# Size and home pool of the two epsilon constant tiles, and the SBUF layout that follows from them

A Trainium2 kernel in Tile, reviewed for correctness before it was run.

## The reference

~~~python
import jax, jax.numpy as jnp
from jax import lax
import numpy as np
D_MODEL = 1024
BATCH = 1
SEQ = 512
DEPTH = 1
DEC_BATCH = 1
DEC_SEQ = 64
PAST_LEN = 256
CHUNK = 64
Q_BLOCK = 128
EPS = 1e-6
SSD_HEADS = 8
SSD_HEAD_DIM = 64
SSD_WIDTH = SSD_HEADS * SSD_HEAD_DIM
SSD_GROUPS = 2
D_STATE = 128
CONV_W = 4
CONV_DIM = SSD_WIDTH + 2 * SSD_GROUPS * D_STATE
MLA_HEADS = 8
QK_NOPE = 64
QK_ROPE = 32
V_HEAD = 64
Q_LORA = 256
KV_LORA = 128
MLA_WIDTH = MLA_HEADS * V_HEAD
ROPE_BASE = 10000.0
MIX_WIDTH = SSD_WIDTH + MLA_WIDTH
S_Z = SSD_WIDTH
S_XBC = S_Z + CONV_DIM
S_DT = S_XBC + SSD_HEADS
S_Q = S_DT + Q_LORA
IN_PROJ = S_Q + KV_LORA + QK_ROPE
D_FF = -(-(8 * D_MODEL) // (3 * 256)) * 256
kernel_name = "hybrid_ssd_mla_streaming_step"
def rmsnorm(x, w):
    xf = x.astype(jnp.float32)
    y = xf * lax.rsqrt(jnp.mean(xf * xf, axis=-1, keepdims=True) + EPS)
    return (y * w.astype(jnp.float32)).astype(x.dtype)
def rope_tables(pos):
    inv = 1.0 / (ROPE_BASE ** (jnp.arange(0, QK_ROPE, 2, dtype=jnp.float32) / QK_ROPE))
    ang = pos.astype(jnp.float32)[:, None] * inv[None, :]
    return jnp.cos(ang), jnp.sin(ang)
def apply_rope(x, cos, sin):
    x1, x2 = jnp.split(x.astype(jnp.float32), 2, axis=-1)
    return jnp.concatenate([x1 * cos - x2 * sin, x1 * sin + x2 * cos], axis=-1).astype(x.dtype)
def causal_conv(u, buf, w, b):
    T = u.shape[1]
    up = jnp.concatenate([buf.astype(u.dtype), u], axis=1)
    y = b
    for k in range(CONV_W):
        y = y + up[:, k:k + T] * w[k]
    return jax.nn.silu(y), up[:, -(CONV_W - 1):]
def ssd_scan(xh, dt, A, Bm, Cm, h0):
    b, T = xh.shape[:2]
    L = min(CHUNK, T)
    nc = T // L
    hg = SSD_HEADS // SSD_GROUPS
    f32 = jnp.float32
    def to_chunks(a):
        return jnp.moveaxis(a.reshape((b, nc, L) + a.shape[2:]), 1, 0)
    xc = to_chunks(xh.astype(f32).reshape(b, T, SSD_GROUPS, hg, SSD_HEAD_DIM))
    dtc = to_chunks(dt.reshape(b, T, SSD_GROUPS, hg))
    Bc = to_chunks(Bm.astype(f32))
    Cc = to_chunks(Cm.astype(f32))
    causal = jnp.tril(jnp.ones((L, L), dtype=bool))[None, :, :, None, None]
    A_g = A.reshape(SSD_GROUPS, hg)
    def step(h, inp):
        x, d, Bk, Ck = inp
        cum = jnp.cumsum(d * A_g, axis=1)
        seg = cum[:, :, None] - cum[:, None, :]
        decay = jnp.where(causal, jnp.exp(jnp.where(causal, seg, 0.0)), 0.0)
        cb = jnp.einsum('blgn,bsgn->blsg', Ck, Bk)
        wts = decay * cb[..., None] * d[:, None]
        y = jnp.einsum('blsgh,bsghp->blghp', wts, x)
        y = y + jnp.einsum('blgn,bghpn,blgh->blghp', Ck, h, jnp.exp(cum))
        last = cum[:, -1]
        w_end = jnp.exp(last[:, None] - cum) * d
        h_new = jnp.exp(last)[..., None, None] * h + jnp.einsum('blgh,blghp,blgn->bghpn', w_end, x, Bk)
        return h_new, y
    h_init = h0.astype(f32).reshape(b, SSD_GROUPS, hg, SSD_HEAD_DIM, D_STATE)
    hT, ys = lax.scan(step, h_init, (xc, dtc, Bc, Cc))
    y = jnp.moveaxis(ys, 0, 1).reshape(b, T, SSD_HEADS, SSD_HEAD_DIM)
    return y, hT.reshape(b, SSD_HEADS, SSD_HEAD_DIM, D_STATE).astype(h0.dtype)
def mla_attend(q_lat, q_rope, q_pos, keys_c, keys_r, k_pos):
    b, T = q_lat.shape[:2]
    qb = min(Q_BLOCK, T)
    nb = T // qb
    scale = (QK_NOPE + QK_ROPE) ** -0.5
    k_chunk = k_pos // CHUNK
    def block(args):
        ql, qr, qp = args
        s = (jnp.einsum('bqhl,bkl->bhqk', ql, keys_c, preferred_element_type=jnp.float32)
             + jnp.einsum('bqhr,bkr->bhqk', qr, keys_r, preferred_element_type=jnp.float32))
        mask = k_chunk[None, :] <= (qp // CHUNK)[:, None]
        s = jnp.where(mask, s * scale, -jnp.inf)
        pr = jax.nn.softmax(s, axis=-1).astype(keys_c.dtype)
        return jnp.einsum('bhqk,bkl->bqhl', pr, keys_c)
    def split(a):
        return jnp.moveaxis(a.reshape((b, nb, qb) + a.shape[2:]), 1, 0)
    out = lax.map(block, (split(q_lat), split(q_rope), q_pos.reshape(nb, qb)))
    return jnp.moveaxis(out, 0, 1).reshape(b, T, MLA_HEADS, KV_LORA)
def hybrid_layer(x, ckv_past, krope_past, ssm_h0, conv_buf, p):
    b, T, _ = x.shape
    P = ckv_past.shape[1]
    h = rmsnorm(x, p['norm_mix'])
    proj = h @ p['w_in']
    z = proj[..., :S_Z]
    xbc = proj[..., S_Z:S_XBC]
    dt_raw = proj[..., S_XBC:S_DT]
    cq = proj[..., S_DT:S_Q]
    ckv_raw = proj[..., S_Q:]
    xbc, conv_new = causal_conv(xbc, conv_buf, p['conv_w'], p['conv_b'])
    xs = xbc[..., :SSD_WIDTH]
    Bm = xbc[..., SSD_WIDTH:SSD_WIDTH + SSD_GROUPS * D_STATE].reshape(b, T, SSD_GROUPS, D_STATE)
    Cm = xbc[..., SSD_WIDTH + SSD_GROUPS * D_STATE:].reshape(b, T, SSD_GROUPS, D_STATE)
    dt = jax.nn.softplus(dt_raw.astype(jnp.float32) + p['dt_bias'].astype(jnp.float32))
    A = -jnp.exp(p['a_log'].astype(jnp.float32))
    xh = xs.reshape(b, T, SSD_HEADS, SSD_HEAD_DIM)
    y, h_new = ssd_scan(xh, dt, A, Bm, Cm, ssm_h0)
    y = y + p['d_skip'].astype(jnp.float32)[:, None] * xh.astype(jnp.float32)
    y = y.reshape(b, T, SSD_WIDTH) * jax.nn.silu(z.astype(jnp.float32))
    y_ssd = rmsnorm(y, p['ssd_norm']).astype(x.dtype)
    q_pos = P + jnp.arange(T)
    cos, sin = rope_tables(q_pos)
    q = (rmsnorm(cq, p['q_norm']) @ p['w_uq']).reshape(b, T, MLA_HEADS, QK_NOPE + QK_ROPE)
    q_nope = q[..., :QK_NOPE]
    q_rope = apply_rope(q[..., QK_NOPE:], cos[:, None], sin[:, None])
    c_kv = rmsnorm(ckv_raw[..., :KV_LORA], p['kv_norm'])
    k_rope = apply_rope(ckv_raw[..., KV_LORA:], cos, sin)
    q_lat = jnp.einsum('bthd,lhd->bthl', q_nope, p['w_uk'])
    keys_c = jnp.concatenate([ckv_past.astype(c_kv.dtype), c_kv], axis=1)
    keys_r = jnp.concatenate([krope_past.astype(k_rope.dtype), k_rope], axis=1)
    o_lat = mla_attend(q_lat, q_rope, q_pos, keys_c, keys_r, jnp.arange(P + T))
    o = jnp.einsum('bthl,lhd->bthd', o_lat, p['w_uv']).reshape(b, T, MLA_WIDTH)
    x = x + jnp.concatenate([y_ssd, o], axis=-1) @ p['w_out']
    hf = rmsnorm(x, p['norm_ffn'])
    x = x + (jax.nn.silu(hf @ p['w_gate']) * (hf @ p['w_up'])) @ p['w_down']
    return x, c_kv, k_rope, h_new, conv_new
def setup_inputs(seed: int = 0) -> dict:
    key = jax.random.key(seed)
    ks = jax.random.split(key, 32)
    f32 = jnp.float32
    nrm = lambda k, shape, s: jax.random.normal(k, shape, f32) * s
    gain = lambda k, shape: 1.0 + 0.02 * jax.random.normal(k, shape, f32)
    dt0 = jnp.exp(jax.random.uniform(ks[20], (DEPTH, SSD_HEADS), f32, np.log(1e-3), np.log(1e-1)))
    return {
        "x_prompt": jax.random.normal(ks[0], (BATCH, SEQ, D_MODEL), f32),
        "x_sample": jax.random.normal(ks[1], (DEC_BATCH, DEC_SEQ, D_MODEL), f32),
        "cache_mla_ckv": jax.random.normal(ks[2], (DEPTH, DEC_BATCH, PAST_LEN, KV_LORA), f32),
        "cache_mla_krope": jax.random.normal(ks[3], (DEPTH, DEC_BATCH, PAST_LEN, QK_ROPE), f32),
        "state_ssm": nrm(ks[4], (DEPTH, DEC_BATCH, SSD_HEADS, SSD_HEAD_DIM, D_STATE), 0.1),
        "state_conv": jax.random.normal(ks[5], (DEPTH, DEC_BATCH, CONV_W - 1, CONV_DIM), f32),
        "w_in": nrm(ks[6], (DEPTH, D_MODEL, IN_PROJ), D_MODEL ** -0.5),
        "w_uq": nrm(ks[7], (DEPTH, Q_LORA, MLA_HEADS * (QK_NOPE + QK_ROPE)), Q_LORA ** -0.5),
        "w_uk": nrm(ks[8], (DEPTH, KV_LORA, MLA_HEADS, QK_NOPE), KV_LORA ** -0.5),
        "w_uv": nrm(ks[9], (DEPTH, KV_LORA, MLA_HEADS, V_HEAD), KV_LORA ** -0.5),
        "w_out": nrm(ks[10], (DEPTH, MIX_WIDTH, D_MODEL), MIX_WIDTH ** -0.5),
        "norm_mix": gain(ks[11], (DEPTH, D_MODEL)),
        "q_norm": gain(ks[12], (DEPTH, Q_LORA)),
        "kv_norm": gain(ks[13], (DEPTH, KV_LORA)),
        "ssd_norm": gain(ks[14], (DEPTH, SSD_WIDTH)),
        "conv_w": nrm(ks[15], (DEPTH, CONV_W, CONV_DIM), CONV_W ** -0.5),
        "conv_b": nrm(ks[16], (DEPTH, CONV_DIM), 0.01),
        "dt_bias": dt0 + jnp.log(-jnp.expm1(-dt0)),
        "a_log": jnp.log(jax.random.uniform(ks[17], (DEPTH, SSD_HEADS), f32, 1.0, 16.0)),
        "d_skip": 1.0 + 0.1 * jax.random.normal(ks[18], (DEPTH, SSD_HEADS), f32),
        "norm_ffn": gain(ks[19], (DEPTH, D_MODEL)),
        "w_gate": nrm(ks[21], (DEPTH, D_MODEL, D_FF), D_MODEL ** -0.5),
        "w_up": nrm(ks[22], (DEPTH, D_MODEL, D_FF), D_MODEL ** -0.5),
        "w_down": nrm(ks[23], (DEPTH, D_FF, D_MODEL), D_FF ** -0.5),
        "norm_final": gain(ks[24], (D_MODEL,)),
    }
def reference(x_prompt, x_sample, cache_mla_ckv, cache_mla_krope, state_ssm, state_conv,
              w_in, w_uq, w_uk, w_uv, w_out, norm_mix, q_norm, kv_norm, ssd_norm,
              conv_w, conv_b, dt_bias, a_log, d_skip, norm_ffn, w_gate, w_up, w_down, norm_final):
    xp, xs = x_prompt, x_sample
    bp = xp.shape[0]
    p_ckv, p_kr, p_ssm, p_conv = [], [], [], []
    s_ckv, s_kr, s_ssm, s_conv = [], [], [], []
    for l in range(DEPTH):
        p = {"w_in": w_in[l], "w_uq": w_uq[l], "w_uk": w_uk[l], "w_uv": w_uv[l], "w_out": w_out[l],
             "norm_mix": norm_mix[l], "q_norm": q_norm[l], "kv_norm": kv_norm[l], "ssd_norm": ssd_norm[l],
             "conv_w": conv_w[l], "conv_b": conv_b[l], "dt_bias": dt_bias[l], "a_log": a_log[l],
             "d_skip": d_skip[l], "norm_ffn": norm_ffn[l], "w_gate": w_gate[l], "w_up": w_up[l],
             "w_down": w_down[l]}
        xp, ckv, kr, hs, cb = hybrid_layer(
            xp,
            jnp.zeros((bp, 0, KV_LORA), xp.dtype),
            jnp.zeros((bp, 0, QK_ROPE), xp.dtype),
            jnp.zeros((bp, SSD_HEADS, SSD_HEAD_DIM, D_STATE), state_ssm.dtype),
            jnp.zeros((bp, CONV_W - 1, CONV_DIM), xp.dtype),
            p)
        p_ckv.append(ckv); p_kr.append(kr); p_ssm.append(hs); p_conv.append(cb)
        xs, ckv, kr, hs, cb = hybrid_layer(xs, cache_mla_ckv[l], cache_mla_krope[l], state_ssm[l], state_conv[l], p)
        s_ckv.append(ckv); s_kr.append(kr); s_ssm.append(hs); s_conv.append(cb)
    y_prompt = rmsnorm(xp, norm_final)
    y_sample = rmsnorm(xs, norm_final)
    return (y_prompt, y_sample,
            jnp.stack(p_ckv), jnp.stack(p_kr), jnp.stack(p_ssm), jnp.stack(p_conv),
            jnp.stack(s_ckv), jnp.stack(s_kr), jnp.stack(s_ssm), jnp.stack(s_conv))
_drawn_inputs = setup_inputs
def setup_inputs(seed=0):
    import zlib
    import numpy as np
    out = dict(_drawn_inputs(seed))
    spreads = {}
    factors = {'q_norm': 8.0,
     'kv_norm': 2.739,
     'ssd_norm': 4.772,
     'conv_b': 3.564,
     'norm_ffn': 4.526,
     'norm_final': 8.09,
     'cache_mla_krope': 3.032}
    for name, (base, spread) in spreads.items():
        noise = np.random.default_rng([zlib.crc32(name.encode()), seed]).standard_normal(out[name].shape)
        drawn = base * np.exp(spread * noise) if base else spread * noise
        out[name] = __import__('jax').numpy.asarray(drawn.astype(out[name].dtype))
    for name, factor in factors.items():
        out[name] = (out[name] * factor).astype(out[name].dtype)
    return out
~~~

## The kernel before

This version passed the check below.

Parts that the change does not touch are left out, as marked.

~~~python
from contextlib import ExitStack
import numpy as np
import concourse.bacc as bacc
import concourse.bass as bass
import concourse.tile as tile
from concourse import mybir
from concourse.bass_utils import run_bass_kernel_spmd
from concourse._compat import with_exitstack
F32 = mybir.dt.float32
F32R = mybir.dt.float32r
AF = mybir.ActivationFunctionType
ALU = mybir.AluOpType
AX = mybir.AxisListType.X
PSUM = bass.MemoryType.PSUM
DRAM = bass.MemoryType.DRAM
P = 128
D = 1024
KT = D // P
TP, TS = 512, 64
T = TP + TS
TH = T // 2
PAST = 256
NKEY = T + PAST
H = 8
LQ, LKV = 256, 128
NOPE, ROPE, HD = 64, 32, 64
DFF = 2816
FT = DFF // P
FH = FT // 2
EPS = 1e-6
SCALE = (NOPE + ROPE) ** -0.5
UPW = 3 + TP + 3 + TS
LAST = 18
C_NM, C_NF, C_NL, C_QN, C_KN, C_SN = 0, 8, 16, 24, 26, 27
C_CW, C_CB, C_DS, C_DB, C_AL, C_N = 31, 63, 71, 75, 83, 91
WT_XBC, WT_Z = 0, 8
SM_M = 48
ORDER_CONV = "c3 c6 D c0 c2 U K R c4 c1 c5 c7 Q"
ORDER_SSD = "z0 a4 e4 b4 a0 z2 z1 s4 e0 a1 e1 z3 b0 P g4 s0 a2 g0 b1 s1 v0 v1 e2 a3 e3 g1 p0 b2 q00 k00 k01 q01 p1 k11 s2 b3 s3 g3 g2 k10 q10"
ORDER_ATT = "q11 N S03 y0 y1 y2 S01 S02 S00 S04 S13 y3 T00 X t0 S12 S11 T02 T01 F0 S14 p2 q20 V0 k20 k21 q21 S23 S10 W0 p3 T11 S24 S22 q30 F2 T12 T10 S21 k30 q31 k31 F3 S20 t1 V1 W1 S33 S32 T20 S30 t2 T21 T22 S34 V2 W2 T32 S31 F4 F5 F7 T31 T30 t3 F6 W3 V3"
ORDER_FFN = "O0 O1 Q0 G0 O2 x0 O3 Q1 Q3 O5 x1 Q2 O4 Q4 O6 x2 O7 Q5 x3 Q7 Q6"
@with_exitstack
def hybrid_layer_kernel(ctx: ExitStack, tc: tile.TileContext, a, o):
    nc = tc.nc
    pe, act, dve, pool, sp = nc.tensor, nc.scalar, nc.vector, nc.gpsimd, nc.sync
    def open_pool(name, **kw):
        p = tc.tile_pool(name=name, reuse_waits="tile", **kw)
        return p, p.__enter__()
    def close(p):
        p.__exit__(None, None, None)
    cst = ctx.enter_context(tc.tile_pool(name="cst", bufs=1))
    tpool = ctx.enter_context(tc.tile_pool(name="tpool", bufs=7))
    wpool = ctx.enter_context(tc.tile_pool(name="wpool", bufs=7))
    midp = ctx.enter_context(tc.tile_pool(name="midp", bufs=1))
    cpool = ctx.enter_context(tc.tile_pool(name="cpool", bufs=5))
    a_, apool = open_pool("apool", bufs=4)
    y_, ypool = open_pool("ypool", bufs=4, side="right")
    dpool = ctx.enter_context(tc.tile_pool(name="dpool", bufs=1, space=DRAM))
    psA_, psA = open_pool("psA", bufs=2, space=PSUM)
    def slot(pl, tag, name, **kw):
        return pl.tile([P, 2, T], F32, tag=tag, name=name, **kw)
    def tmp(name, w=T):
        return tpool.tile([P, UPW], F32, tag="t", name=name)[:, :w]
    def halves(ap):
        return ap.rearrange("p (a b) -> p a b", a=2)
    par = cst.tile([P, C_N], F32, name="par")
    act.dma_start(par, a["par"])
    act.preload_act_table_set("natural_log_exp_and_others")
    ident = cst.tile([P, P], F32, name="ident")
    upper = cst.tile([P, P], F32, name="upper")
    ones = cst.tile([P, P], F32, name="ones")
    pool.memset(ones, 1.0)
    epsb = cst.tile([P, 1], F32, name="epsb")
    pool.memset(epsb, EPS)
    nepsb = cst.tile([P, 1], F32, name="nepsb")
    pool.memset(nepsb, -0.5 * EPS)
    def col(c):
        return par[:, c : c + 1]
    wout = [wpool]
    def wslot(wp, name, dt=F32):
        return wp.tile([P, 1024], dt, tag="w", name=name)
    def split_weights(raw, name, wp=None):
        n = raw.shape[1]
        hi, lo = (wslot(wp or wout[0], f"{z}_{name}", F32R)[:, :n] for z in ("wh", "wl"))
        act.copy(hi, raw)
        dve.tensor_tensor(lo, raw, hi.bitcast(F32), ALU.subtract)
        return hi, lo
    def weights(src, n, name):
        raw = wslot(wpool, f"wr_{name}")
        sp.dma_start(raw[:, :n], src)
        return split_weights(raw[:, :n], name)
    def product(ps, terms, n, start=True, stop=True, m=P):
        last = len(terms) - 1
        for k, ((whi, wlo), (xhi, xlo)) in enumerate(terms):
            for i, (w, x) in enumerate(((whi, xhi), (whi, xlo), (wlo, xhi))):
                for hf in range(2):
                    pe.matmul(
                        ps[:m, hf, :n], w, x[:, hf * n : (hf + 1) * n],
                        start=start and k == 0 and i == 0, stop=stop and k == last and i == 2,
                    )
    def wk(w, k, m=P):
        return tuple(z[:, k * m : (k + 1) * m] for z in w)
    def hilo(s):
        r = s.bitcast(F32R)
        return r[:, 0], r[:, 1]
    def split_scaled(s, src, g):
        act.activation(s.bitcast(F32R)[:, 0], src, AF.Copy if g is None else AF.Identity, scale=1.0 if g is None else g)
        if g is None:
            dve.tensor_tensor(s.bitcast(F32R)[:, 1], src, s[:, 0], ALU.subtract)
        else:
            dve.scalar_tensor_tensor(s.bitcast(F32R)[:, 1], src, g, s[:, 0], ALU.mult, ALU.subtract)
    def sum_squares(ssq, src, first):
        if first:
            act.activation(ssq, src, AF.Square)
        else:
            q = tmp("sq", src.shape[1])
            act.activation(q, src, AF.Square)
            dve.tensor_tensor(ssq, ssq, q, ALU.add)
    def mm_tile(name):
        return psA.tile([P, 2, 512], F32, tag="mm", name=name)
    def channel_sums(ssq, ps):
        for hf in range(2):
            pe.matmul(ps[:, hf, :TH], ones, ssq[:, hf * TH : (hf + 1) * TH], start=True, stop=True)
        return ps
    def norm_steps(R, src, n, view=lambda z: z, eps=True):
        w = R.shape[1] if len(R.shape) == 2 else T
        y0, nv, u = (view(tmp(f"nr_{z}", w)) for z in "yvu")
        def first():
            act.activation(y0, src, AF.Ln, scale=1.0 / n, bias=epsb if eps else 0.0)
            dve.tensor_scalar(nv, src, -0.5 / n, -0.5 * EPS if eps else 0.0, ALU.mult, ALU.add)
            act.activation(y0, y0, AF.Exp, scale=-0.5)
            act.activation(u, y0, AF.Square)
        def second():
            dve.tensor_tensor(u, u, nv, ALU.mult)
            dve.scalar_tensor_tensor(R, u, 1.5, y0, ALU.add, ALU.mult)
        return first, second, nv
    def norm_half(R, src, n, view=lambda z: z):
        first, second, nv = norm_steps(R, src, n, view)
        first()
        second()
        return nv
    def norm_factor(R, ps, n):
        norm_half(halves(R), ps[:, :, :TH], n, halves)
    NF = 3
    psS_, psS = open_pool("psS", bufs=1, space=PSUM)
    st_, st = open_pool("st", bufs=3, side="right")
    xs = []
    ssq = tmp("ssq_x")
    R1 = cst.tile([P, T], F32, name="R1")
    R1h = halves(R1)
    pss = [psS.tile([P, 2, 512], F32, name=f"ps_first{i}") for i in range(2)] + [mm_tile("ps_first2")]
    warm = mm_tile("ps_warm")
    for i in range(8):
        pe.matmul(warm[:, 0, :P], ones, ones, start=True, stop=True)
    xsd, bc, sz = (midp.tile([P, 4, T], F32, tag=z, name=z) for z in ("xsd", "bc", "sz"))
    xrs = []
    for k in range(KT):
        xr = (xsd, bc)[k // 4][:, k % 4]
        xrs.append(xr)
        sp.dma_start(xr, a["xT"][:, k])
        wr = st.tile([P, NF * P], F32, tag="raw", name=f"wr_first{k}", bufs=KT)
        wh = st.tile([P, NF * P], F32R, tag="hi", name=f"wh_first{k}")
        wl = st.tile([P, NF * P], F32R, tag="lo", name=f"wl_first{k}")
        sp.dma_start(wr, a["w_first"][:, k])
        s = slot(ypool if k < 4 else apool, "a1" if k < 4 else "a2", f"xs{k}")
        xs.append(hilo(s))
        split_scaled(s, xr, col(C_NM + k))
        (dve.tensor_copy if k == 0 else act.copy)(wh, wr)
        dve.tensor_tensor(wl, wr, wh.bitcast(F32), ALU.subtract)
        sum_squares(ssq, xr, k == 0)
        if k == KT - 1:
            with tc.high_priority(60):
                norm_factor(R1, channel_sums(ssq, mm_tile("ps_norm")), D)
        for i in range(NF):
            product(pss[i], [(wk((wh, wl), i), xs[k])], TH, start=k == 0, stop=k == KT - 1)
    close(st_)
    ck_, ckp = open_pool("ckp", bufs=1, side="right")
    ckv = ckp.tile([P, 2, NKEY], F32R, name="ckv")
    krall = ckp.tile([ROPE, NKEY], F32, name="krall")
    qk_, qkp = open_pool("qkp", bufs=1, side="right")
    qk_bufs = [
        (qkp.tile([100, 2, T], F32, name=f"qs{i}"), qkp.tile([100, 2, NKEY], F32, name=f"ks{i}")) for i in range(2)
    ]
    for z, n, v, k0 in ((0, T, -1e30, 0), (1, NKEY, 1.0, 64)):
        m = qk_bufs[0][z][96:100]
        pool.memset(m, v)
        for sign in (1, -1):
            pool.affine_select(
                out=m, in_=m, pattern=[[0, 2], [sign, n]], compare_op=ALU.is_ge, fill=0.0,
                base=-k0 if sign > 0 else k0 + 63, channel_multiplier=-128 * sign,
            )
        pool.dma_start(qk_bufs[1][z][96:100], m)
    rot_, rotp = open_pool("rotp", bufs=1, side="right")
    ckf = slot(cpool, "c", "ckf").rearrange("p a b -> p (a b)")[:, :NKEY]
    ssy = R1
    sp.dma_start(ident, a["ident"])
    sp.dma_start(ckf[:, T:], a["cache_ckvT"])
    ckr = tmp("ckr")
    dve.tensor_tensor(halves(ckr), pss[0][:, :, :TH], R1h, ALU.mult)
    cq = slot(cpool, "c", "cq")
    cs = slot(cpool, "c", "cos_sin")
    sp.dma_start(cs, a["cos_sin"])
    ssq2, ssk = tmp("ssq2"), tmp("ssk")
    Rq = tmp("Rq")
    for k in range(2):
        dve.tensor_tensor(halves(cq[:, k]), pss[1 + k][:, :, :TH], R1h, ALU.mult)
    close(psS_)
    psB_, psb = open_pool("psB", bufs=2, space=PSUM)
    def small_ps(tag, name):
        return psb.tile([P, 512], F32, tag=tag, name=name)
    def norm_ps():
        return psb.tile([P, 2, 512], F32, tag="nm", name="ps_norm", bufs=1)
    def steps(order, **do):
        for z in order.split():
            do[z[0]](*(int(i) for i in z[1:]))
    def in_tile(t, m=P):
        w = weights(a["w_in"][t][:, : KT * m], KT * m, f"in{t}")
        ps = mm_tile(f"ps_in{t}")
        product(ps, [(wk(w, k, m), xs[k]) for k in range(KT)], TH, m=m)
        return ps[:m, :, :TH]
    k1, k2, kr1, kr2, kt, qt0, qt1 = (
        rotp.tile([P, T], F32, name=z) for z in ("k1", "k2", "kr1", "kr2", "kt", "qt0", "qt1")
    )
    wsm = rotp.tile([P, KT, SM_M], F32, name="w_small")
    sp.dma_start(wsm, a["w_small"])
    dve.tensor_tensor(wsm, wsm, par[:, C_NM : C_NM + KT].unsqueeze(2).to_broadcast([P, KT, SM_M]), ALU.mult)
    pss_ = mm_tile("ps_small")[:, 0, :TH]
    for k in range(KT):
        for hf in range(2):
            pe.matmul(
                pss_[64 * hf : 64 * hf + SM_M], wsm[:, k], xrs[k][:, hf * TH : (hf + 1) * TH],
                start=k == 0, stop=k == KT - 1,
            )
    for hf in range(2):
        cols = slice(hf * TH, (hf + 1) * TH)
        for z, r0, n in ((k1, 0, 24), (k2, 32, 16)):
            r = slice(64 * hf + r0, 64 * hf + r0 + n)
            dve.tensor_tensor(z[0:n, cols], pss_[r], R1[r, cols], ALU.mult)
    sum_squares(ssk, ckr, True)
    for k in range(2):
        sum_squares(ssq2, cq[:, k], k == 0)
    Rk = tmp("Rk")
    norm_factor(Rk, channel_sums(ssk, norm_ps()), LKV)
    norm_factor(Rq, channel_sums(ssq2, norm_ps()), LQ)
    dve.tensor_scalar(Rq, Rq, SCALE, None, ALU.mult)
    dve.tensor_tensor(cq, cq, Rq.unsqueeze(1).to_broadcast([P, 2, T]), ALU.mult)
    dve.scalar_tensor_tensor(ckf[:, :T], ckr, col(C_KN), Rk, ALU.mult, ALU.mult)
    pool.dma_start(o["ckvT"], ckf[:, :T])
    act.copy(ckv[:, 0], ckf)
    dve.tensor_tensor(ckv[:, 1], ckf, ckv.bitcast(F32)[:, 0], ALU.subtract)
    cqn = []
    for k in range(2):
        s = slot(cpool, "c", f"cqn{k}")
        split_scaled(s, cq[:, k], col(C_QN + k))
        cqn.append(hilo(s))
    sp.dma_start(upper, a["upper"])
    NCH = 5
    NC8 = NCH * H
    g1 = lambda name, w=NC8: ckp.tile([P, w], F32, name=name)
    ch = lambda z: z.rearrange("p (c h) -> p c h", h=H)
    dt, e, s1, qq, acc = g1("dt"), g1("sp_e"), g1("sp_s"), g1("sp_q"), g1("sp_a")
    ea, dA, cum, ncum = g1("ea", H), g1("dA"), g1("cum"), g1("ncum")
    cumT = ckp.tile([NC8, P], F32, name="cumT")
    cumD = dpool.tile([NC8, P], F32, name="cumD")
    def step_sizes():
        pdt = small_ps("sc", "ps_dt")
        for c in range(NCH):
            n = P if c < 4 else TS
            pe.transpose(pdt[:n, c * 24 : c * 24 + 24], k1[0:24, c * P : c * P + n], ident[:24, :24])
        pool.memset(dt, 0.0)
        dv = pdt[:, : 24 * NCH].rearrange("p (c h) -> p c h", h=24)[:, :, 16:24]
        dve.tensor_copy(ch(dt)[:, :4], dv[:, :4])
        dve.tensor_copy(ch(dt)[:TS, 4], dv[:TS, 4])
        dve.tensor_tensor(ch(dt), ch(dt), par[:, C_DB : C_DB + H].unsqueeze(1).to_broadcast([P, NCH, H]), ALU.add)
        act.activation(e, dt, AF.Abs)
# ... lines 276 to 299 left out
    hcw = cst.tile([P, 40], F32, name="hcw")
    dve.tensor_scalar(hcw, par[:, C_CW : C_CW + 40], 0.5, None, ALU.mult)
    hist = cst.tile([P, 8, 3], F32, name="hist")
    sp.dma_start(hist, a["state_convT"])
    nconv = cst.tile([P, 8, 6], F32, name="nconv")
# ... lines 305 to 354 left out
    close(psA_)
    psQ_, psq = open_pool("psQ", bufs=3, space=PSUM)
    psH_, psh = open_pool("psH", bufs=2, space=PSUM)
    def bank(tag, name):
        return (psq if tag == "sc" else psh).tile([P, 512], F32, tag=tag, name=name, bufs={"sc": 3, "pp": 3, "hm": 2}[tag])
# ... lines 360 to 369 left out
    def z_tile(t):
# ... lines 371 to 376 left out
        dve.scalar_tensor_tensor(sz[:, t], th, 1.0, zh, ALU.add, ALU.mult)
    ssd_, sd = open_pool("ssd", bufs=2, side="right")
    hs = sd.tile([P, 512], F32, tag="hT", name="h_s0", bufs=3)
    sp.dma_start(hs, a["state_ssmT"])
    half, pre = {}, {}
    hT = {4: hs, 0: None}
    def chunk_a(c):
        L = P if c < 4 else TS
        t0 = c * P
        tk = slice(t0, t0 + L)
        cb = sd.tile([P, H, P], F32, tag="cumb", name=f"cumb{c}")
        sp.dma_start(cb, cumD[c * H : c * H + H].unsqueeze(0).to_broadcast([P, H, P]))
        el = sd.tile([P, H], F32, tag="el", name=f"el{c}")
        act.activation(el, cb[:, :, L - 1], AF.Exp)
        ecp = sd.tile([P, 4, P], F32, tag="ecp", name=f"ecp{c}")
# ... lines 392 to 397 left out
        xdt = sd.tile([P, 512], F32, tag="xdt", name=f"xdt{c}")
# ... lines 399 to 406 left out
        bt = sd.tile([P, 256], F32, tag="bt", name=f"bt{c}")
        act.copy(bt[:L], pb[:L, :256])
        half[c] = L, tk, cb, ecp, el, xdt, pb, bt
    def chunk_e(c):
# ... lines 411 to 415 left out
        E = sd.tile([P, H, P], F32, tag="E", name=f"E{c}")
# ... lines 417 to 419 left out
        xw = sd.tile([P, 512], F32, tag="xw", name=f"xw{c}")
# ... lines 421 to 451 left out
    def chunk_s(c):
# ... lines 453 to 457 left out
        hn = sd.tile([P, 512], F32, tag="hT", name=f"h_{c}", bufs=3)
# ... lines 459 to 470 left out
    def gate(c):
        L = P if c < 4 else TS
# ... lines 473 to 481 left out
    KTILES = [(i * P, P) for i in range(4)] + [(TP, TS), (T, P), (T + P, P)]
# ... lines 483 to 522 left out
    close(ssd_)
    att_, ap_ = open_pool("att", bufs=1, side="right")
    prs, pts = {}, {}
    def soft(p, i, scs, nk):
        n = len(scs)
        mx = ap_.tile([P, 2], F32, tag="mx", name="mx", bufs=4)
        sm = ap_.tile([P, 2], F32, tag="sm", name="sm", bufs=4)
        pr = ap_.tile([P, n, nk], F32, tag=f"pr{i}", name=f"pr_{p}_{i}", bufs=2)
# ... lines 531 to 556 left out
    SBLOCKS = ((0, 0, TS), (1, TS, P), (2, TS + P, P))
    def turn(p, b0):
        bs = ((0,), (1,), (2, 3))[b0]
        w = sum(4 - b for b in bs) * P
        pt = ap_.tile([P, 2, w], F32, tag=f"pt{bs[0]}", name=f"pt{p}_{bs[0]}")
# ... lines 562 to 569 left out
    def turn_s(p):
        pt = ap_.tile([P, 3 * P], F32, tag="pts", name=f"pts{p}")
# ... lines 572 to 622 left out
    def cat_tile(t):
        dve.scalar_tensor_tensor(xsd[:, t], xsd[:, t], col(C_SN + t), Ry, ALU.mult, ALU.mult)
        s = slot(ypool, "a1", f"cat_y{t}")
        split_scaled(s, xsd[:, t], None)
        cat_y.append(hilo(s))
    def load_x2():
        for i2, tag in enumerate(("bc", "sz")):
            z = midp.tile([P, 4, T], F32, tag=tag, name=f"x2_{i2}")
# ... lines 631 to 634 left out
    steps(
        ORDER_ATT, g=gate, N=norm_y, y=cat_tile, X=load_x2, S=scores, T=turn, t=turn_s, V=values, W=values_s,
        F=lambda t: out_tile((0,), t), **pairs,
# ... lines 638 to 642 left out
    w2pool = ctx.enter_context(tc.tile_pool(name="w2pool", bufs=11, reuse_waits="tile"))
    xop = ctx.enter_context(tc.tile_pool(name="xop", bufs=1, reuse_waits="tile"))
    fz = midp.tile([P, 4, T], F32, tag="xsd", name="fz")
# ... lines 646 to 649 left out
    def x_operands(kp):
        last = len(xops) == 3
        if last:
            close(y_)
            pl = ctx.enter_context(tc.tile_pool(name="xop_last", bufs=1, reuse_waits="tile"))
        z = (pl if last else xop).tile([P, 2, 7, TH], F32, name=f"xop{kp}")
# ... lines 656 to 700 left out
    KPS = tuple(int(z[1]) for z in ORDER_FFN.split() if z[0] == "x")
    PRODUCTS = (("A11", XB11), ("A12", XB21), ("S4", XB22), ("A22", XT4), ("S1", XT1), ("S2", XT2), ("S3", XT3))
# ... lines 703 to 714 left out
    HC = [slice(hf * TH, (hf + 1) * TH) for hf in range(2)]
# ... lines 716 to 722 left out
    ORDER = (1, 6, 2, 5, 3, 7, 4)
# ... lines 724 to 760 left out
    def pair_operands(k):
        b = raw_pair[k]
        if len(pair_tiles) < 2:
            pair_tiles.append(midp.tile([P, 4, T], F32, tag=("bc", "sz")[len(pair_tiles)], name=f"pair{k}"))
# ... lines 765 to 811 left out
    acc = [dpool.tile([KT, P, T], F32, name=f"acc{i}") for i in range(2)]
# ... lines 813 to 837 left out
    DOWN = {
        1: (0, 4, "B11"), 2: (0, 5, "B21"), 3: (1, 6, "B22"), 4: (0, 1, "T4"), 5: (1, 0, "T1"), 6: (1, 4, "T2"), 7: (1, 2, "T3"),
    }
    def down_steps(fs, m):
# ... lines 842 to 875 left out
        L, R = HC
# ... lines 877 to 907 left out
    CUTS = (0, 2, 6, 10, 14, LAST, FT)
    PAIRED = range(2, LAST)
    PARTS = tuple(range(i, j) for i, j in zip(CUTS, CUTS[1:]))
# ... lines 911 to 945 left out
    for i2, tag in enumerate(("bc", "sz")):
        x2t[i2] = z = midp.tile([P, 4, T], F32, tag=tag, name=f"sum_{i2}")
# ... lines 948 to 953 left out
    NL = len(prev)
# ... lines 955 to 976 left out
    SENDS = ((2, sp), (3, act), (4, sp), (5, act), (0, sp), (6, act), (7, sp), (1, act))
    def send(i, t, n, q):
        q.dma_start(o["yT"][:, t : t + n, parts[i]], x2t[t // 4][:, t % 4 : t % 4 + n, parts[i]])
    POOLS = ((), (0, 1))
    ORDERS = ((0, 4, 1, 5, 2, 3, 6, 7), (0, 2, 3, 1, 4, 5, 6, 7))
    OUTS = {3: (0, 1), 4: (2, 3), 5: (4,), 6: (5,), 7: (6, 7)}
# ... lines 983 to 1005 left out
    BL = [slice(b, b + P) for b in range(0, W1, P)]
# ... lines 1007 to 1071 left out
def issue_in_order(tc, nc):
    engines = {"PE": nc.tensor, "DVE": nc.vector, "ACT": nc.scalar, "POOL": nc.gpsimd, "SP": nc.sync}
    info = mybir.DependencyInfo(mybir.DependencyClass.NoSync, mybir.DependencyReason.DATA)
    for name, text in ISSUE.items():
        made = [i for i in nc.cur_bb.bb.instructions if i.engine == engines[name].engine]
        order = list(_places(text))
        for a, b in zip(order, order[1:]):
            tc.add_manual_dep(made[b], made[a].name, info, reason="issue order")
ISSUE = {
# ... lines 1081 to 1167 left out
def _tables():
# ... lines 1169 to 1172 left out
    return np.tile(cs, (H, 1, 1))
def _layout(v):
# ... lines 1175 to 1219 left out
    ins["par"] = c(np.concatenate([
# ... lines 1221 to 1224 left out
        np.tile(f("dt_bias")[0], (P, 1)), np.tile(f("a_log")[0], (P, 1)),
# ... lines 1226 to 1230 left out
_OUTS = {
    "yT": (P, KT, T), "ckvT": (LKV, T), "kropeT": (ROPE, T), "ssm_pT": (P, 512), "ssm_sT": (P, 512), "convT": (P, 8, 6),
}
def kernel(**inputs):
    ins = _layout(inputs)
    nc = bacc.Bacc("TRN2", target_bir_lowering=False, num_devices=1)
    a = {n: nc.dram_tensor(f"in_{n}", z.shape, mybir.dt.from_np(z.dtype), kind="ExternalInput").ap() for n, z in ins.items()}
    o = {n: nc.dram_tensor(f"out_{n}", s, F32, kind="ExternalOutput").ap() for n, s in _OUTS.items()}
# ... lines 1239 to 1251 left out
~~~

## The change

The change adjusts the SBUF layout without changing any computation. The `epsb` column becomes the first column of a 96-byte tile in `cst`. The `nepsb` column moves to a 224-byte tile at the start of the right-hand stack in `ypool`, so the pools on both sides start at better-aligned addresses. Both constants keep their value, their shape of `[P, 1]` and their place in the instruction order.

~~~diff
--- before.py
+++ after.py
@@ -69,11 +69,11 @@
     ident = cst.tile([P, P], F32, name="ident")
     upper = cst.tile([P, P], F32, name="upper")
     ones = cst.tile([P, P], F32, name="ones")
     pool.memset(ones, 1.0)
-    epsb = cst.tile([P, 1], F32, name="epsb")
+    epsb = cst.tile([P, 24], F32, name="epsb")[:, :1]
     pool.memset(epsb, EPS)
-    nepsb = cst.tile([P, 1], F32, name="nepsb")
+    nepsb = ypool.tile([P, 56], F32, name="nepsb", bufs=1)[:, :1]
     pool.memset(nepsb, -0.5 * EPS)
     def col(c):
         return par[:, c : c + 1]
     wout = [wpool]
~~~

## The check

The check is the build for the chip, then a run in the instruction-level simulator with its race detector on. The run must end, and the outputs must be finite and agree with the reference within bounds. The ways it can end:

A. it passes
B. a data race: two accesses to the same memory (SBUF, PSUM or DRAM) that nothing orders, a PSUM bank conflict among them
C. a semaphore race: a wait that different increments can meet, or an increment or clear that is not ordered with a wait and can change what the wait sees
D. deadlock or hang: instructions wait on each other for ever, whether the build finds the cycle, the simulator stops, or the run times out
E. NaN or inf turns up in an output or on the way
F. wrong values: finite, but they differ from the reference by more than the check allows
G. a read of memory that was never written or still holds another tile's data, or an access out of bounds
H. the build refuses the kernel: no space, an operand or instruction that the hardware rules do not allow, or a check of the builder such as low-precision accumulation
I. the chip stops the program with an error

## The review, before the run

**Lifetime of `nepsb` (least trusted place).** `cst` is entered on `ctx` and lives to the end. `ypool` comes from `open_pool` and ends at `close(y_)` in `x_operands`, when `len(xops) == 3`, which is step `x3` of `ORDER_FFN`. `xop_last` is opened next and can take those bytes. A read of `nepsb` traced after `x3` would touch a closed pool.

No visible line reads `nepsb`. `norm_steps`, which serves `R1`, `Rk` and `Rq`, takes `bias=epsb` on ACT. For the negative half it uses the immediate `-0.5 * EPS` in `dve.tensor_scalar`. The long-lived constant `epsb` stays in `cst`, and only `nepsb` moves, which fits a constant that is dead or used early. The hidden final norm could still read it, so this is not fully closed.

**Pool already open.** `y_, ypool = open_pool("ypool", bufs=4, side="right")` comes before the constants. `bufs=1` with its own name gives a separate tag, so the four `a1` slots for `xs0..3` and later `cat_y` are neither shared nor resized. Overriding `bufs` per tile is already done in `st` and `psb`.

**Space.** With rounding to 32 bytes, the two constants took 64 bytes in `cst`. Now `epsb` takes 96 there and `nepsb` takes 224 in `ypool`. That is 32 more on the left and 224 more on the right.

The tight visible phase is the start of the FFN, before `x3`:
- `cst`: about 4736 before
- `tpool`: 7 × 2336 = 16352
- `wpool`: 28672
- `midp`: 27648
- `cpool`: 23040
- `w2pool`: 45056
- `xop`: 3 × 16128 = 48384
- `ypool`: 18432

These sum to 212320 bytes. The Trainium skill's "SBUF — State Buffer" gives about 208 KiB usable, taken here as about 212,800 bytes. The new sum is 212576, which leaves about 200 bytes. Hidden small tiles in `cst` could use some of this, so a refusal for space is possible but not indicated. After `close(y_)`, `xop_last` replaces `ypool` with 16128 bytes, which is smaller.

**Alignment.** 96 and 224 are multiples of 32. On the visible tiles, `ypool` plus `ckp` now come to 18656 + 11808 = 30464 = 119 × 256, so the sizes look chosen for alignment. Every operand still starts on a 4-byte boundary, which is all that fp32 needs.

**Unwritten columns.** `pool.memset(epsb, EPS)` and `pool.memset(nepsb, -0.5 * EPS)` write only column 0. The names are bound to the `[:, :1]` view, so no reader can reach columns 1 to 23 or 1 to 55. No NaN can enter this way.

**Operand form.** `bias=epsb` now receives a sliced view instead of a whole tile. `col(c)` passes the same kind of view as `scale`, and `tmp` returns slices of tiles whose handle is not kept. Shape and dtype are unchanged.

**Issue order.** `issue_in_order` indexes the instructions of each engine by position. The change keeps three POOL memsets in the same order and adds nothing, so every index in `ISSUE` names the same instruction.

**Dependencies and reuse.** The memset-to-activation edge for `epsb` is tracked as before. Left and right pools move by 256 bytes relative to each other. A `w2pool` or `xop` slot may therefore overlap a different old tile of `att`, `qkp` or `ckp` and gain a wait.

Such waits point from later pools to tiles of pools that were closed earlier. A cycle would need the manual order to place an FFN consumer ahead of the last reader of such a tile. This is unlikely but cannot be excluded with `ISSUE` hidden. A missing wait, and so a race, is less likely because Tile derives these waits from addresses.

**PSUM, semaphores, numerics.** No PSUM tile, matmul flag, DMA or arithmetic changes. Both values are the same.

Chances: A 0.70, B 0.02, C 0.01, D 0.05, E 0.01, F 0.03, G 0.06, H 0.11, I 0.01.

Forecast: A

## The result

The version passed the check.

## An earlier try

An earlier version of this change deadlocked:

~~~text
DeadlockException: Deadlock detected!
  line 1241, in kernel: with tile.TileContext(nc, schedule_with_timeline_sim=True) as tc:
~~~

From that version to this one:

~~~diff
--- before.py
+++ after.py
@@ -43,20 +43,18 @@
 def hybrid_layer_kernel(ctx: ExitStack, tc: tile.TileContext, a, o):
     nc = tc.nc
     pe, act, dve, pool, sp = nc.tensor, nc.scalar, nc.vector, nc.gpsimd, nc.sync
     def open_pool(name, **kw):
         p = tc.tile_pool(name=name, reuse_waits="tile", **kw)
         return p, p.__enter__()
     def close(p):
         p.__exit__(None, None, None)
     cst = ctx.enter_context(tc.tile_pool(name="cst", bufs=1))
-    edge = ctx.enter_context(tc.tile_pool(name="edge", bufs=1, side="right"))
-    edge.tile([P, 56], F32, name="edge")
     tpool = ctx.enter_context(tc.tile_pool(name="tpool", bufs=7))
     wpool = ctx.enter_context(tc.tile_pool(name="wpool", bufs=7))
     midp = ctx.enter_context(tc.tile_pool(name="midp", bufs=1))
     cpool = ctx.enter_context(tc.tile_pool(name="cpool", bufs=5))
     a_, apool = open_pool("apool", bufs=4)
     y_, ypool = open_pool("ypool", bufs=4, side="right")
     dpool = ctx.enter_context(tc.tile_pool(name="dpool", bufs=1, space=DRAM))
     psA_, psA = open_pool("psA", bufs=2, space=PSUM)
     def slot(pl, tag, name, **kw):
@@ -66,21 +64,21 @@
     def halves(ap):
         return ap.rearrange("p (a b) -> p a b", a=2)
     par = cst.tile([P, C_N], F32, name="par")
     act.dma_start(par, a["par"])
     act.preload_act_table_set("natural_log_exp_and_others")
     ident = cst.tile([P, P], F32, name="ident")
     upper = cst.tile([P, P], F32, name="upper")
     ones = cst.tile([P, P], F32, name="ones")
     pool.memset(ones, 1.0)
-    epsb = cst.tile([P, 16], F32, name="epsb")[:, :1]
+    epsb = cst.tile([P, 24], F32, name="epsb")[:, :1]
     pool.memset(epsb, EPS)
-    nepsb = cst.tile([P, 1], F32, name="nepsb")
+    nepsb = ypool.tile([P, 56], F32, name="nepsb", bufs=1)[:, :1]
     pool.memset(nepsb, -0.5 * EPS)
     def col(c):
         return par[:, c : c + 1]
     wout = [wpool]
     def wslot(wp, name, dt=F32):
         return wp.tile([P, 1024], dt, tag="w", name=name)
     def split_weights(raw, name, wp=None):
         n = raw.shape[1]
         hi, lo = (wslot(wp or wout[0], f"{z}_{name}", F32R)[:, :n] for z in ("wh", "wl"))
~~~

## Why

The change moves addresses and leaves the arithmetic alone. Three things have to hold: the constants stay valid for their readers, the layout still fits, and the schedule still closes.

**The written column.** `epsb` and `nepsb` are bound to `[:, :1]`. `pool.memset(epsb, EPS)` and `pool.memset(nepsb, -0.5 * EPS)` fill exactly that column. The padding columns have no name a reader could use. Had `epsb` been bound to the whole tile with the memset still on column 0, `bias=epsb` would no longer have been a `[P, 1]` operand, and 23 of its columns would never have been written. That slip is not run.

**Order on `epsb`.** POOL writes it and ACT reads it through `bias=epsb if eps else 0.0`. Tile tracks that edge from the accesses, as it did before the change.

**Lifetime of `nepsb`.** It now ends with `close(y_)` in `x_operands`. No printed line reads it, and the passing run shows no read that the simulator refused. Whether a line left out reads it before that close is not shown.

**Space.** Rounded to 32 bytes, the constants' share of the left side grows from 64 to 96 bytes, and the right side grows by 224. The review's sum of 212576 bytes against about 212,800 is consistent with the build accepting the kernel. Tiles in lines left out are not in that sum.

**The earlier try.** It used the same byte counts. In `cst`, `epsb` of `[P, 16]` took 64 bytes and `nepsb` took 32, 96 together. The present `[P, 24]` takes 96 alone. On the right, `edge.tile([P, 56], F32, name="edge")` took 224 bytes, as `nepsb` of `[P, 56]` does now.

So every later tile placed before `ypool` closes should start at the same address in both versions, provided a right-side pool places its tags from the outer end of the stack in the order of their first `tile()` calls. `nepsb` comes before the first `a1` tile in the code. That placement is not shown. If it holds, the new addresses did not by themselves cause the deadlock, because the passing version has them too.

What then differs includes how the 224 bytes are held:
- The `edge` tile is never bound to a name and no instruction writes it. `nepsb` is written by a memset.
- `edge` is a separate pool entered on `ctx`, so it lasts to the end. `nepsb` lives in `ypool`, which closes at `x3`.
- `ypool` is opened with `reuse_waits="tile"`. `edge` is not.

Tile gives a tile its slot at its first write. The `edge` tile has no first write, so it would never be given its slot.

The failure came on leaving `TileContext`, where the schedule is made.

The message names only that `with` line, and no tile or instruction. The waiter and the holder are therefore not known. A wait that depends on `edge` outliving `ypool`, or on its different pool options, is not excluded. An `edge` tile with a memset added is not run, nor is `nepsb` in `ypool` without its memset.

**Reuse waits.** Left and right come 256 bytes closer together, so a later tile may overlap a different old one and gain a wait. With `issue_in_order` fixing the order of the instructions that `ISSUE` lists, such a wait could close a cycle. The passing build shows it does not for these sizes. Apart from the version before the change, other sizes are not run.

## On a chip

The simulator pass does not measure time on a chip, so whether the shifted addresses help or hurt speed is open; nothing shown settles it. Legality of the new starts rests on the Trainium skill's "SBUF — State Buffer" page, which asks that an operand start at a multiple of its element size; at 32-byte padding every fp32 tile does.

## The review in hindsight

The forecast was right. The deciding steps were the written-column argument (`[:, :1]` on both the memset and the name), the byte count with about 200 bytes to spare, and the note that three POOL memsets stay in the same order and nothing is added, so `issue_in_order` still indexes the same instructions.

One statement holds for most of the bytes of `ypool`, but perhaps not for those of `nepsb`: "`xop_last` is opened next and can take those bytes." `xop_last` is opened without `side="right"`. With the review's sums, the left side ends near 212576 − 18656 + 16128 = 210048 bytes. `nepsb`, if it sits at the outer end of the right stack, as the review's intent has it, begins near 212,800 − 224, about 212,600. Under that placement `xop_last` does not reach it. Under the opposite placement inside `ypool` it would.

The sentence that a race is less likely "because Tile derives these waits from addresses" rests on a general rule about Tile, not on a line of this kernel.

The review kept deadlock at 0.05 and named added reuse waits as its route. The earlier try did deadlock, but at what looks like the same layout, so that route is probably not what separated the two versions.

## What to carry to other kernels

When a tile exists only to shift addresses, prefer padding a constant that the kernel already has to opening a pool for it: here a version with a never-written pad in its own pool deadlocked, and one that padded a written constant to the same number of bytes passed. Count padded sizes on both sides of the stack for the two versions; if they match, look at how the bytes are held before blaming the layout. For a constant moved into a pool that closes early, list every reader against the close.
